# Constant-table load split in two, first norm and transposes pipelined per row tile, and last-row selection matmuls regrouped

A Trainium2 kernel in raw Bass, reviewed for correctness before it was run.

## The reference

~~~python
import math
import jax, jax.numpy as jnp
from jax import lax
import numpy as np
D_MODEL = 1024
BATCH = 1
SEQ = 512
DEPTH = 1
D_MIX = D_MODEL
DA_HEADS = 4
DA_HEAD_DIM = 64
DA_V_DIM = 2 * DA_HEAD_DIM
DA_WIDTH = DA_HEADS * DA_V_DIM
RW_HEAD = 64
RW_WIDTH = D_MIX - DA_WIDTH
RW_HEADS = RW_WIDTH // RW_HEAD
DECAY_LORA = 64
AAA_LORA = 64
GATE_LORA = 128
DA_COLS = 3 * DA_WIDTH
RW_COLS = 3 * RW_WIDTH + DECAY_LORA + AAA_LORA + GATE_LORA
IN_COLS = DA_COLS + RW_COLS
ROPE_THETA = 10000.0
Q_BLOCK = 128
N_EXPERTS = 32
TOP_K = 4
D_FF = D_MODEL
SWIGLU_ALPHA = 1.702
SWIGLU_LIMIT = 7.0
MOE_BLOCK = 128
NORM_EPS = 1e-5
GN_EPS = 64e-5
kernel_name = "hybrid_diffattn_rwkv7_moe"
F32 = jnp.float32
def rmsnorm(x, w):
    x32 = x.astype(F32)
    y = x32 * lax.rsqrt(jnp.mean(x32 * x32, axis=-1, keepdims=True) + NORM_EPS)
    return (y * w.astype(F32)).astype(x.dtype)
def rope_tables(positions):
    inv = ROPE_THETA ** (-jnp.arange(0, DA_HEAD_DIM, 2, dtype=F32) / DA_HEAD_DIM)
    ang = positions.astype(F32)[..., None] * inv
    return jnp.cos(ang), jnp.sin(ang)
def apply_rope(x, cos, sin):
    c = cos[:, :, None, None, :]
    s = sin[:, :, None, None, :]
    x1, x2 = jnp.split(x.astype(F32), 2, axis=-1)
    return jnp.concatenate([x1 * c - x2 * s, x2 * c + x1 * s], axis=-1).astype(x.dtype)
def diff_attention(q, k, v, lam, lam_init, subln_w):
    B, S = q.shape[0], q.shape[1]
    nb = S // Q_BLOCK
    scale = DA_HEAD_DIM ** -0.5
    kt = jnp.transpose(k, (0, 2, 3, 1, 4))
    vt = jnp.transpose(v, (0, 2, 1, 3))
    qb = q.reshape(B, nb, Q_BLOCK, DA_HEADS, 2, DA_HEAD_DIM).transpose(1, 0, 3, 4, 2, 5)
    key_pos = jnp.arange(S)
    def block(args):
        qi, i = args
        s = jnp.einsum('bhcqd,bhckd->bhcqk', qi, kt, preferred_element_type=F32) * scale
        qpos = i * Q_BLOCK + jnp.arange(Q_BLOCK)
        s = jnp.where(key_pos[None, :] <= qpos[:, None], s, -jnp.inf)
        p = jax.nn.softmax(s, axis=-1)
        a = p[:, :, 0] - lam * p[:, :, 1]
        return jnp.einsum('bhqk,bhkd->bhqd', a.astype(vt.dtype), vt)
    o = lax.map(block, (qb, jnp.arange(nb)))
    o = o.transpose(1, 0, 3, 2, 4).reshape(B, S, DA_HEADS, DA_V_DIM)
    o = rmsnorm(o, subln_w) * (1.0 - lam_init)
    return o.reshape(B, S, DA_WIDTH)
def rwkv7_scan(r, w, k, v, kk, a):
    B, S_len, H, N = r.shape
    def step(st, inp):
        r_t, w_t, k_t, v_t, kk_t, a_t = inp
        sa = jnp.einsum('bhvk,bhk->bhv', st, kk_t)
        st = (st * w_t[:, :, None, :]
              - sa[..., None] * (kk_t * a_t)[:, :, None, :]
              + v_t[..., None] * k_t[:, :, None, :])
        y = jnp.einsum('bhvk,bhk->bhv', st, r_t)
        return st, y
    xs = tuple(jnp.moveaxis(t.astype(F32), 1, 0) for t in (r, w, k, v, kk, a))
    st0 = jnp.zeros((B, H, N, N), F32)
    _, y = lax.scan(step, st0, xs)
    return jnp.moveaxis(y, 0, 1)
def rwkv7_group(p, mu, w0, w2, a0, a2, g2, k_k, k_a, r_k, lnx_w, lnx_b):
    B, S = p.shape[0], p.shape[1]
    prev = jnp.pad(p, ((0, 0), (1, 0), (0, 0)))[:, :-1]
    p = p + mu * (prev - p)
    c0, c1, c2 = RW_WIDTH, 2 * RW_WIDTH, 3 * RW_WIDTH
    c3, c4 = c2 + DECAY_LORA, c2 + DECAY_LORA + AAA_LORA
    r, k, v, wd, ad, gd = jnp.split(p, [c0, c1, c2, c3, c4], axis=-1)
    wlog = -jax.nn.softplus(-(w0 + jnp.tanh(wd) @ w2).astype(F32)) - 0.5
    decay = jnp.exp(-jnp.exp(wlog))
    a = jax.nn.sigmoid((a0 + ad @ a2).astype(F32))
    g = jax.nn.sigmoid(gd) @ g2
    heads = lambda t: t.reshape(B, S, RW_HEADS, RW_HEAD)
    kk = heads((k * k_k).astype(F32))
    kk = kk / jnp.maximum(jnp.sqrt(jnp.sum(kk * kk, axis=-1, keepdims=True)), 1e-12)
    k = k.astype(F32) * (1.0 + (a - 1.0) * k_a.astype(F32))
    rh, kh, vh, ah = heads(r.astype(F32)), heads(k), heads(v.astype(F32)), heads(a)
    y = rwkv7_scan(rh, heads(decay), kh, vh, kk, ah)
    mean = jnp.mean(y, axis=-1, keepdims=True)
    var = jnp.mean(jnp.square(y - mean), axis=-1, keepdims=True)
    yn = ((y - mean) * lax.rsqrt(var + GN_EPS)).reshape(B, S, RW_WIDTH)
    yn = yn * lnx_w.astype(F32) + lnx_b.astype(F32)
    bonus = jnp.sum(rh * kh * r_k.astype(F32), axis=-1, keepdims=True) * vh
    out = (yn + bonus.reshape(B, S, RW_WIDTH)) * g.astype(F32)
    return out.astype(p.dtype)
def moe_ffn(h, router_w, router_b, mlp1_w, mlp1_b, mlp2_w, mlp2_b):
    B, S, D = h.shape
    T = B * S
    xf = h.reshape(T, D)
    logits = (xf @ router_w + router_b).astype(F32)
    top_val, top_idx = lax.top_k(logits, TOP_K)
    gates = jax.nn.softmax(top_val, axis=-1)
    M = T * TOP_K
    e_flat = top_idx.reshape(M)
    tok_flat = jnp.arange(M, dtype=jnp.int32) // TOP_K
    gate_flat = gates.reshape(M)
    order = jnp.argsort(e_flat)
    e_s, tok_s, gate_s = e_flat[order], tok_flat[order], gate_flat[order]
    counts = jnp.bincount(e_flat, length=N_EXPERTS)
    start = jnp.cumsum(counts) - counts
    padded = (counts + MOE_BLOCK - 1) // MOE_BLOCK * MOE_BLOCK
    pend = jnp.cumsum(padded)
    pstart = pend - padded
    dest = pstart[e_s] + (jnp.arange(M) - start[e_s])
    P = M + N_EXPERTS * MOE_BLOCK
    row_tok = jnp.full((P,), T, jnp.int32).at[dest].set(tok_s)
    row_gate = jnp.zeros((P,), F32).at[dest].set(gate_s)
    nblk = P // MOE_BLOCK
    blk_expert = jnp.minimum(jnp.searchsorted(pend, jnp.arange(nblk) * MOE_BLOCK, side='right'), N_EXPERTS - 1)
    x_pad = jnp.concatenate([xf, jnp.zeros((1, D), xf.dtype)], axis=0)
    def block(args):
        toks, e = args
        xb = x_pad[toks]
        gu = xb @ mlp1_w[e] + mlp1_b[e]
        gate, up = gu[..., ::2], gu[..., 1::2]
        gate = jnp.minimum(gate, SWIGLU_LIMIT)
        up = jnp.clip(up, -SWIGLU_LIMIT, SWIGLU_LIMIT)
        act = (up + 1.0) * gate * jax.nn.sigmoid(SWIGLU_ALPHA * gate)
        return act @ mlp2_w[e] + mlp2_b[e]
    y = lax.map(block, (row_tok.reshape(nblk, MOE_BLOCK), blk_expert)).reshape(P, D)
    y = (y.astype(F32) * row_gate[:, None]).astype(h.dtype)
    out = jnp.zeros((T + 1, D), h.dtype).at[row_tok].add(y)[:T]
    return out.reshape(B, S, D)
def setup_inputs(seed: int = 0) -> dict:
    key = jax.random.key(seed)
    ks = jax.random.split(key, 32)
    L = DEPTH
    nrm = lambda k, shape, scale: jax.random.normal(k, shape, F32) * scale
    uni = lambda k, shape, lo, hi: jax.random.uniform(k, shape, F32, lo, hi)
    return {
        'x': nrm(ks[0], (BATCH, SEQ, D_MODEL), 1.0),
        'positions': jnp.broadcast_to(jnp.arange(SEQ, dtype=jnp.int32), (BATCH, SEQ)),
        'attn_norm_w': 1.0 + nrm(ks[1], (L, D_MODEL), 0.02),
        'w_in': nrm(ks[2], (L, D_MODEL, IN_COLS), D_MODEL ** -0.5),
        'shift_mu': uni(ks[3], (L, RW_COLS), 0.0, 1.0),
        'lambda_q1': nrm(ks[4], (L, DA_HEAD_DIM), 0.1),
        'lambda_k1': nrm(ks[5], (L, DA_HEAD_DIM), 0.1),
        'lambda_q2': nrm(ks[6], (L, DA_HEAD_DIM), 0.1),
        'lambda_k2': nrm(ks[7], (L, DA_HEAD_DIM), 0.1),
        'subln_w': 1.0 + nrm(ks[8], (L, DA_V_DIM), 0.02),
        'rw_w0': uni(ks[9], (L, RW_WIDTH), -6.0, 0.0),
        'rw_w2': nrm(ks[10], (L, DECAY_LORA, RW_WIDTH), 0.1 * DECAY_LORA ** -0.5),
        'rw_a0': nrm(ks[11], (L, RW_WIDTH), 0.5),
        'rw_a2': nrm(ks[12], (L, AAA_LORA, RW_WIDTH), AAA_LORA ** -0.5),
        'rw_g2': nrm(ks[13], (L, GATE_LORA, RW_WIDTH), GATE_LORA ** -0.5),
        'rw_k_k': 0.85 + nrm(ks[14], (L, RW_WIDTH), 0.02),
        'rw_k_a': 1.0 + nrm(ks[15], (L, RW_WIDTH), 0.02),
        'rw_r_k': nrm(ks[16], (L, RW_HEADS, RW_HEAD), 0.1),
        'rw_lnx_w': 1.0 + nrm(ks[17], (L, RW_WIDTH), 0.02),
        'rw_lnx_b': nrm(ks[18], (L, RW_WIDTH), 0.01),
        'w_out': nrm(ks[19], (L, D_MIX, D_MODEL), D_MIX ** -0.5),
        'ffn_norm_w': 1.0 + nrm(ks[20], (L, D_MODEL), 0.02),
        'router_w': nrm(ks[21], (L, D_MODEL, N_EXPERTS), D_MODEL ** -0.5),
        'router_b': nrm(ks[22], (L, N_EXPERTS), 0.01),
        'mlp1_w': nrm(ks[23], (L, N_EXPERTS, D_MODEL, 2 * D_FF), D_MODEL ** -0.5),
        'mlp1_b': nrm(ks[24], (L, N_EXPERTS, 2 * D_FF), 0.01),
        'mlp2_w': nrm(ks[25], (L, N_EXPERTS, D_FF, D_MODEL), D_FF ** -0.5),
        'mlp2_b': nrm(ks[26], (L, N_EXPERTS, D_MODEL), 0.01),
        'final_norm_w': 1.0 + nrm(ks[27], (D_MODEL,), 0.02),
    }
def reference(x, positions, attn_norm_w, w_in, shift_mu, lambda_q1, lambda_k1, lambda_q2, lambda_k2,
              subln_w, rw_w0, rw_w2, rw_a0, rw_a2, rw_g2, rw_k_k, rw_k_a, rw_r_k, rw_lnx_w, rw_lnx_b,
              w_out, ffn_norm_w, router_w, router_b, mlp1_w, mlp1_b, mlp2_w, mlp2_b, final_norm_w):
    B, S = x.shape[0], x.shape[1]
    cos, sin = rope_tables(positions)
    for l in range(DEPTH):
        h = rmsnorm(x, attn_norm_w[l])
        p = h @ w_in[l]
        q, k, v, p_rw = jnp.split(p, [DA_WIDTH, 2 * DA_WIDTH, 3 * DA_WIDTH], axis=-1)
        q = apply_rope(q.reshape(B, S, DA_HEADS, 2, DA_HEAD_DIM), cos, sin)
        k = apply_rope(k.reshape(B, S, DA_HEADS, 2, DA_HEAD_DIM), cos, sin)
        v = v.reshape(B, S, DA_HEADS, DA_V_DIM)
        lam_init = 0.8 - 0.6 * math.exp(-0.3 * l)
        lam = (jnp.exp(jnp.sum(lambda_q1[l].astype(F32) * lambda_k1[l].astype(F32)))
               - jnp.exp(jnp.sum(lambda_q2[l].astype(F32) * lambda_k2[l].astype(F32))) + lam_init)
        o_da = diff_attention(q, k, v, lam, lam_init, subln_w[l])
        o_rw = rwkv7_group(p_rw, shift_mu[l], rw_w0[l], rw_w2[l], rw_a0[l], rw_a2[l], rw_g2[l],
                           rw_k_k[l], rw_k_a[l], rw_r_k[l], rw_lnx_w[l], rw_lnx_b[l])
        x = x + jnp.concatenate([o_da, o_rw.astype(o_da.dtype)], axis=-1) @ w_out[l]
        h = rmsnorm(x, ffn_norm_w[l])
        x = x + moe_ffn(h, router_w[l], router_b[l], mlp1_w[l], mlp1_b[l], mlp2_w[l], mlp2_b[l])
    return rmsnorm(x, final_norm_w)
_drawn_inputs = setup_inputs
def setup_inputs(seed=0):
    import zlib
    import numpy as np
    out = dict(_drawn_inputs(seed))
    spreads = {}
    factors = {'rw_w2': 4.49,
     'rw_k_k': 3.197,
     'rw_k_a': 3.497,
     'rw_lnx_w': 3.203,
     'rw_lnx_b': 4.143,
     'mlp1_b': 8.0,
     'mlp2_b': 8.0,
     'final_norm_w': 3.118}
    for name, (base, spread) in spreads.items():
        noise = np.random.default_rng([zlib.crc32(name.encode()), seed]).standard_normal(out[name].shape)
        drawn = base * np.exp(spread * noise) if base else spread * noise
        out[name] = __import__('jax').numpy.asarray(drawn.astype(out[name].dtype))
    for name, factor in factors.items():
        out[name] = (out[name] * factor).astype(out[name].dtype)
    return out
~~~

## The kernel before

This version passed the check below.

Parts that the change does not touch are left out, as marked.

~~~python
from contextlib import ExitStack
import numpy as np
import concourse.bass as bass
from concourse import mybir
F32 = mybir.dt.float32
F32R = mybir.dt.float32r
I32 = mybir.dt.int32
U32 = mybir.dt.uint32
ALU = mybir.AluOpType
ACT = mybir.ActivationFunctionType
AX = mybir.AxisListType
P = 128
D = 1024
S = 512
NT = S // P
KT = D // P
IN_TILES = 26
HEADS = 4
CH = 64
NCH = S // CH
LEVELS = (2, 4, 8, 16, 32)
NORM_EPS = 1e-5
GN_EPS = 64e-5
LAM_INIT = 0.8 - 0.6 * 1.0
E_HALF = float(np.exp(-0.5))
EXPERTS = 32
TURNS = EXPERTS + 1
INDEXED = EXPERTS + 2
SUMMED = 3
SELECTED = SUMMED + 1
SCATTERED = EXPERTS - 2
LAST_ROWS = (0, 3, 1, 2)
PIECES = 12
DOWN = 4
STREAM = EXPERTS * PIECES
RAW = 6
RING = 4
SIG_MAX = float(1.0 / (1.0 + np.exp(-1.702 * 7.0)))
ROUNDS = S // P
BIG = 4096.0
NPAR = 10
NEG = -1e30
def constant_tables():
    p = np.arange(P)[:, None]
    c = np.arange(P)[None, :]
    same = p // CH == c // CH
    r, k = p % CH, np.arange(CH)[None, :]
    m1 = (r < k).astype(np.float32)
    m2 = (r <= k).astype(np.float32)
    level = [((r // (2 * b) == k // (2 * b)) & ((r // b) % 2 == 1) & ((k // b) % 2 == 0)) for b in LEVELS]
    pair = r // 2 == k // 2
    t = np.arange(S)[None, :]
    inv = (np.float32(10000.0) ** (-np.arange(0, 64, 2, dtype=np.float32) / np.float32(64))).astype(np.float32)
    parts = {
        "ident": p == c,
        "mask_m1": m1,
        "mask_b2": -m2,
        "mask_k": np.concatenate([m1, m2], 1),
        "level1": np.concatenate([pair & (r % 2 == 1) & (k % 2 == 0), pair & (r % 2 == 0) & (k % 2 == 1)], 1),
        "levels": np.concatenate(level, 1),
        "stack": p % CH == np.arange(CH)[None, :],
        "heads": same,
        "swap": p == (c ^ 32),
        "causal": np.where(c > p, NEG, 0.0),
        "center": (p == c) - same / CH,
        "reset": np.broadcast_to(t % CH != 0, (P, S)),
        "before": p < c,
        "ones": np.ones((P, P)),
        "slot": np.broadcast_to(c, (P, P)),
        "token": np.arange(NT)[None, :] * P + p,
        "spare": S + p,
        "experts": np.broadcast_to(np.arange(EXPERTS)[None, :], (P, EXPERTS)),
        "pick": (p % EXPERTS) == np.arange(TURNS)[None, :],
        "inv": inv[np.arange(P) % 32][:, None],
        "sign": np.where(np.arange(P)[:, None] % 64 < 32, -1.0, 1.0),
        "eps": np.full((P, 1), NORM_EPS),
        "gn_eps": np.full((P, 1), GN_EPS),
    }
    at, out, n = {}, [], 0
    for name, a in parts.items():
        a = np.asarray(a, np.float32)
        at[name] = (n, n + a.shape[1])
        n += a.shape[1]
        out.append(a)
    return np.ascontiguousarray(np.concatenate(out, 1)), at
class Steps:
    def __init__(self, sem, names):
        self.sem, self.names, self.next = sem, list(names), 0
    def step(self, name):
# ... lines 90 to 98 left out
def build_program(nc, d, out):
    _, at = constant_tables()
    with ExitStack() as top:
        def sb(stack, name, shape, dt=F32):
            return stack.enter_context(nc.sbuf_tensor(name, shape, dt))
        def sem(name):
            return top.enter_context(nc.semaphore(name))
        psum = top.enter_context(nc.psum_tensor("psum", [P, 8, 512], F32))
# ... lines 107 to 115 left out
        h2_dram = nc.dram_tensor("h2_rows", (S, D), F32, kind="Internal").ap()
        sum_dram = nc.dram_tensor("sum_rows", (S + P, D), F32, kind="Internal").ap()
        list_dram = nc.dram_tensor("slot_lists", (S * EXPERTS, 2), F32, kind="Internal").ap()
# ... lines 119 to 137 left out
ORDER = ([24, 25, 16, 12, 20]
         + [n for j in range(HEADS) for n in [j, 4 + j, 8 + j] + ([17 + j, 13 + j, 21 + j] if j < HEADS - 1 else [])])
LEAD = 5
# ... lines 141 to 144 left out
MIX_PE = (["lora_w", "lora_a", "kk_sum", "lora_g", "mb", "t_kappa", "t_beta", "t0_0", "t0_1", "mk", "x0_0", "x0_1"]
# ... lines 146 to 149 left out
          + ["wu0", "wu1", "q", "chunk", "a_turn3", "z1", "z2", "o3", "z3", "z4", "z5", "y_in", "z6", "o_turn", "y", "y_sum"])
MIX_ACT = (["sig_w", "kk_sq", "sig_a", "exps", "kk_log", "kk_norm", "grow", "keep", "gate", "e_kappa", "e_beta"]
           + ["exp0", "v_major", "a_major0", "o_copy0", "exp1", "e_khat", "a_major1", "o_copy1", "exp2", "e_v", "a_major2", "o_copy2"]
           + ["e_akv", "exp3", "e_wu0", "e_wu1", "a_major3", "o_copy3", "o_log", "o_rs", "o_n", "gain", "y_sq", "y_log", "y_rs"])
MIX_DVE = (["mix_k", "kk0", "lsum", "mix_r", "mix_v", "kk",
            "kappa", "b", "beta", "rhat", "kmod", "khat"]
           + [f"{a}{h}" for h in range(2) for a in ("x1a", "x1b", "ea")]
           + ["et0_0", "et0_1", "rk", "qc", "kc", "ex0_0", "ex0_1", "qs", "ks", "et1_0", "et1_1", "q", "k", "ex1_0", "ex1_1",
              "ek0", "ek1", "max0"]
           + [n for lv in range(2, 5) for n in [f"et{lv}_0", f"et{lv}_1"] + [f"{a}{lv - 2}" for a in ("rl", "nl", "a")]
              + [f"ex{lv}_0", f"ex{lv}_1"] + [[], [], ["er"], ["bon", "shade"], []][lv] + [f"max{lv - 1}"]]
           + ["rl3", "nl3", "a3", "eg", "eh", "e_q"] + [f"z{c}" for c in range(1, 8)]
           + ["o_out", "y_n", "ot1", "ot2"])
def front(nc, d, sb, sem, st, g, con, ident, psum, bank):
    cst, cols, stat, o_t = (g[k] for k in ("cst", "cols", "stat", "o_t"))
    s_cst, s_cols, s_lam, s_pos = sem("cst_loaded"), sem("cols_loaded"), sem("lam_loaded"), sem("pos_loaded")
    s_x = [sem(f"x_loaded{t}") for t in range(NT)]
    s_w = [sem(f"w_in_loaded{u}") for u in range(2)]
    s_sq, s_sd, s_rstd, s_xn = sem("x_squared"), sem("x_deviation"), sem("x_rstd"), sem("x_normed")
    s_xt, s_hh, s_hl = sem("x_turned"), sem("h_hi"), sem("h_lo")
    s_whi, s_wlo, s_prod, s_out = sem("w_hi"), sem("w_lo"), sem("projected"), sem("p_copied")
    s_zero, s_rope, s_lam1, s_ang = sem("p_zeroed"), sem("rope_steps"), sem("lam_steps"), sem("angles_done")
    s_trig, s_lex, s_lora, s_set, s_set2 = sem("trig_done"), sem("lam_exp"), sem("lora_loaded"), sem("mix_set"), sem("mix_set2")
    s_ready = sem("lora_inputs_ready")
    s_swapped = sem("rope_halves_swapped")
    s_empty, s_emptied = sem("empty_lists_ready"), sem("slot_lists_emptied")
    s_rest, s_part_out = sem("less_and_masks_ready"), sem("own_parts_copied")
    PE = Steps(sem("mix_tensor_steps"), MIX_PE)
    AC = Steps(sem("mix_scalar_steps"), MIX_ACT)
    DV = Steps(sem("mix_vector_steps"), MIX_DVE)
    pall = sb(st, "pall", [P, 6, S + 1])
# ... lines 181 to 236 left out
    empty = o_t[:, 2 * HEADS - 1, 0:S // 2].rearrange("p (r w) -> p r w", w=2)
    block = st.enter_context(nc.Block())
    def tile_bank(n):
        return bank(n % 2 if n < LEAD else 4 + n % 2)
    def tile_of(group, shift=1):
        return pall[:, group, shift:shift + S]
    def less(j, n):
        return rest[:, j * NPAR + n:j * NPAR + n + 1]
    def chunks(a):
        return a.rearrange("p (c k) -> p c k", k=CH)
    def par(j, n):
        return cols[:, first + j * NPAR + n:first + j * NPAR + n + 1]
    @block.sync
    def _(sp):
        for t in range(NT):
            sp.dma_start(work[:, t, :], x_v[:, t, :]).then_inc(s_x[t], 16)
        sp.dma_start(cst[:], d["cst"]).then_inc(s_cst, 16)
        for n in range(IN_TILES):
            if n >= 2:
                sp.wait_ge(s_wlo, n - 1)
            sp.dma_start(w_raw[:, n % 2], w_v[:, :, ORDER[n] * P:(ORDER[n] + 1) * P]).then_inc(s_w[n % 2], 16)
            if n == 2:
                sp.dma_start(lj[:, 0].rearrange("p j n -> p (j n)"), d["w2a2"]).then_inc(s_lora, 16)
                sp.dma_start(lj[:, 1].rearrange("p j n -> p (j n)"), d["g2"]).then_inc(s_lora, 16)
    @block.gpsimd
    def _(pool):
        nc.gpsimd.dma_start(cols[:], d["cols"]).then_inc(s_cols, 16)
        nc.gpsimd.dma_start(posi[:], d["positions"].to_broadcast([P, S])).then_inc(s_pos, 16)
        nc.gpsimd.dma_start(lam[:].rearrange("p a b -> p (a b)"), d["lam"].to_broadcast([P, 256])).then_inc(s_lam, 16)
        nc.gpsimd.memset(zz[:, 0, :], 0.0)
        nc.gpsimd.memset(pe_[:, :, 0:1], 1.0)
        nc.gpsimd.memset(pall[:, :, 0:1], 0.0).then_inc(s_zero, 1)
        pool.wait_ge(s_zero, 1)
        pool.wait_ge(s_cst, 16)
        pool.wait_ge(s_pos, 16)
        step = 0
# ... lines 273 to 310 left out
    def _(act):
        def split(n):
            act.wait_ge(s_w[n % 2], 16 * (n // 2 + 1))
            if n >= 3:
                act.wait_ge(s_prod, n - 2)
            nc.scalar.activation(w_hi[:, n % 3], w_raw[:, n % 2], ACT.Copy).then_inc(s_whi, 1)
        def copy_out(n):
            act.wait_ge(s_prod, n + 1)
            m = place_of(n)
            if n >= 2 and m >= 3:
                nc.scalar.activation(tile_of(m), tile_bank(n), ACT.Copy)
                nc.scalar.activation(rkv[:, m - 3, :], tile_bank(n), ACT.Copy, scale=less((n - 2) // 6, m - 3)).then_inc(s_out, 1)
            else:
                nc.scalar.activation(tile_of(m), tile_bank(n), ACT.Copy, scale=0.125 if n >= 2 and m == 0 else 1.0).then_inc(s_out, 1)
        def logs_and_exponents():
            nc.scalar.add_instruction(mybir.InstLoadActFuncSet(name=nc.get_next_instruction_name(), ins=[], outs=[], act_func_set_id=6))
        squares = (wu[:].rearrange("p h t c -> p (h t c)"), rh[:].rearrange("p h t c -> p (h t c)"),
                   rkv[:, 0:2, :].rearrange("p a s -> p (a s)"), w3[:, 0:2, :].rearrange("p a s -> p (a s)"))
        for t in range(NT):
            act.wait_ge(s_x[t], 16)
            last = nc.scalar.activation(squares[t], work[:, t, :], ACT.Square, accum_out=stat[:, t:t + 1])
        last.then_inc(s_sq, 1)
        act.wait_ge(s_sq, 1)
        act.wait_ge(s_set2, 1)
        nc.scalar.activation(stat[:, 4:8], stat[:, 0:4], ACT.Sqrt, bias=stat[:, 63:64], scale=1.0 / D).then_inc(s_sd, 1)
        act.wait_ge(s_cols, 16)
        act.wait_ge(s_zero, 1)
        split(0)
        split(1)
        for k in range(KT):
            act.wait_ge(s_xt, k + 1)
            nc.scalar.activation(h_hi[:, k, :], bank(k), ACT.Copy, scale=cols[:, k:k + 1]).then_inc(s_hh, 1)
        split(2)
        copy_out(0)
        split(3)
        copy_out(1)
        split(4)
        act.wait_ge(s_set, 2)
        act.sem_inc(AC.sem, AC.ahead())
        nc.scalar.activation(wa[0:64], sq[0:64], ACT.Tanh)
# ... lines 351 to 361 left out
        act.wait_ge(s_lam1, 2)
        nc.scalar.activation(stat[:, 18:20], stat[:, 16:18], ACT.Exp).then_inc(s_lex, 1)
        for j in range(HEADS):
            more = j < HEADS - 1
# ... lines 366 to 376 left out
            def output_copied(i):
# ... lines 378 to 380 left out
                nc.scalar.activation(sc[:, 0, 0:P], bank(7, 0, P), ACT.Square, scale=share,
                                     accum_out=ast[:, 24 + i:25 + i]).then_inc(AC.sem, AC.step(f"o_copy{i}"))
            act.wait_ge(PE.sem, PE.reached(j, "lora_w"))
            nc.scalar.activation(sg_w[:], bank(2), ACT.Sigmoid, bias=par(j, 3)).then_inc(AC.sem, AC.step("sig_w"))
            act.wait_ge(DV.sem, DV.reached(j, "mix_k"))
            nc.scalar.activation(sq[:], k_, ACT.Square, scale=par(j, 5)).then_inc(AC.sem, AC.step("kk_sq"))
            act.wait_ge(PE.sem, PE.reached(j, "lora_a"))
            nc.scalar.activation(aa[:], bank(3), ACT.Sigmoid, bias=par(j, 4)).then_inc(AC.sem, AC.step("sig_a"))
            logs_and_exponents()
            act.wait_ge(DV.sem, DV.reached(j, "lsum"))
            nc.scalar.activation(p_after, chunks(lsum), ACT.Exp, scale=-E_HALF).then_inc(AC.sem, AC.step("exps"))
            act.wait_ge(PE.sem, PE.reached(j, "kk_sum"))
            nc.scalar.activation(sq[:], bank(7), ACT.Ln).then_inc(AC.sem, AC.step("kk_log"))
            act.wait_ge(AC.sem, AC.reached(j, "kk_log"))
            nc.scalar.activation(sq[:], sq[:], ACT.Exp, scale=-0.5).then_inc(AC.sem, AC.step("kk_norm"))
            nc.scalar.activation(pi_[:], lsum, ACT.Exp, scale=E_HALF).then_inc(AC.sem, AC.step("grow"))
            nc.scalar.activation(khat[:], aa[:], ACT.Identity, scale=par(j, 6), bias=less(j, 6)).then_inc(AC.sem, AC.step("keep"))
            act.wait_ge(PE.sem, PE.reached(j, "lora_g"))
            nc.scalar.activation(gate[:], bank(6), ACT.Copy).then_inc(AC.sem, AC.step("gate"))
# ... lines 400 to 406 left out
            act.wait_ge(PE.sem, PE.reached(j, "t_beta"))
            nc.scalar.activation(bn[:].rearrange("p a b -> p (a b)"), bank(7), ACT.Copy, scale=-1.0).then_inc(AC.sem, AC.step("e_beta"))
            if more:
                split(n0 + 3)
# ... lines 411 to 442 left out
            act.wait_ge(AC.sem, AC.reached(j, f"o_copy{NT - 1}"))
            nc.scalar.activation(ast[:, 28:32], ast[:, 24:28], ACT.Ln, bias=con("eps"), scale=1.0 / P).then_inc(AC.sem, AC.step("o_log"))
            act.wait_ge(AC.sem, AC.reached(j, "o_log"))
            nc.scalar.activation(ast[:, 20:24], ast[:, 28:32], ACT.Exp, scale=-0.5).then_inc(AC.sem, AC.step("o_rs"))
            act.wait_ge(AC.sem, AC.reached(j, "o_rs"))
            for i in range(NT):
                last = nc.scalar.activation(on[:, i * P:(i + 1) * P], on[:, i * P:(i + 1) * P], ACT.Copy, scale=ast[:, 20 + i:21 + i])
            last.then_inc(AC.sem, AC.step("o_n"))
            if more:
                copy_out(n0 + 4)
                split(n0 + 7)
            act.wait_ge(DV.sem, DV.reached(j, "shade"))
            nc.scalar.activation(gate[:], gate[:], ACT.Copy, scale=par(j, 8)).then_inc(AC.sem, AC.step("gain"))
            act.wait_ge(PE.sem, PE.reached(j, "y"))
            nc.scalar.activation(ysq[:].rearrange("p (c n) -> p c n", c=2), psum[:, 0:2, 0:256], ACT.Square).then_inc(AC.sem, AC.step("y_sq"))
            if more:
                copy_out(n0 + 5)
            act.wait_ge(PE.sem, PE.reached(j, "y_sum"))
            nc.scalar.activation(yr[:], bank(7), ACT.Ln, bias=con("gn_eps"), scale=1.0 / CH).then_inc(AC.sem, AC.step("y_log"))
            act.wait_ge(AC.sem, AC.reached(j, "y_log"))
            nc.scalar.activation(yr[:], yr[:], ACT.Exp, scale=-0.5).then_inc(AC.sem, AC.step("y_rs"))
    @block.vector
    def _(dve):
        def split(n):
            dve.wait_ge(s_whi, n + 1)
            nc.vector.tensor_tensor(w_lo[:, n % 3], w_raw[:, n % 2], w_hi[:, n % 3].bitcast(F32), ALU.subtract).then_inc(s_wlo, 1)
        nc.vector.memset(stat[:, 63:64], NORM_EPS).then_inc(s_set2, 1)
        dve.wait_ge(s_sd, 1)
        nc.vector.reciprocal(stat[:, 8:12], stat[:, 4:8]).then_inc(s_rstd, 1)
        dve.wait_ge(s_rstd, 1)
        for t in range(NT):
            nc.vector.tensor_scalar(work[:, t, :], work[:, t, :], stat[:, 8 + t:9 + t], None, ALU.mult).then_inc(s_xn, 1)
        split(0)
        split(1)
        for k in range(KT):
            dve.wait_ge(s_hh, k + 1)
            nc.vector.scalar_tensor_tensor(h_lo[:, k, :], bank(k), cols[:, k:k + 1], h_hi[:, k, :].bitcast(F32),
                                           ALU.mult, ALU.subtract).then_inc(s_hl, 1)
        split(2)
        nc.vector.tensor_scalar(rest[:], cols[:, first:first + HEADS * NPAR], -1.0, 1.0, ALU.mult, ALU.add).then_inc(s_rest, 1)
        nc.vector.tensor_copy(masks[:, 0, :], ident)
        nc.vector.tensor_copy(masks[:, 1, :], con("causal")).then_inc(s_rest, 1)
        dve.wait_ge(s_lam, 16)
        for n in range(2):
            if n:
                dve.wait_ge(s_lam1, n)
            nc.vector.tensor_tensor_reduce(lamp[:], lam[:, 2 * n, :], lam[:, 2 * n + 1, :], 1.0, 0.0, ALU.mult, ALU.add,
                                           stat[:, 16 + n:17 + n]).then_inc(s_lam1, 1)
        for n, dst in ((0, sq), (1, aa)):
            split(3 + n)
            dve.wait_ge(s_out, n + 1)
            nc.vector.tensor_tensor(w3[:, n, :], tile_of(n, 0), tile_of(n), ALU.subtract).then_inc(s_set2, 1)
            dve.wait_ge(s_set2, n + 2)
            nc.vector.scalar_tensor_tensor(dst[:], w3[:, n, :], cols[:, KT + n:KT + n + 1], tile_of(n),
                                           ALU.mult, ALU.add).then_inc(s_set, 1)
        split(5)
# ... lines 499 to 502 left out
        for j in range(HEADS):
# ... lines 504 to 512 left out
            def weights(i):
                n = (i + 1) * P
                share, other = ast[:, 32 + 2 * i:34 + 2 * i], ast[:, 40 + i:41 + i]
                dve.wait_ge(AC.sem, AC.reached(j, f"exp{i}"))
                nc.vector.reciprocal(share, ast[:, 8 + 2 * i:10 + 2 * i]).then_inc(DV.sem, DV.step(f"rl{i}"))
                own(f"rl{i}")
                nc.vector.scalar_tensor_tensor(other, ast[:, 8 + 2 * i:9 + 2 * i], stat[:, 21:22], share[:, 1:2], ALU.mult,
# ... lines 520 to 611 left out
            if not j:
                dve.wait_ge(s_lex, 1)
                nc.vector.tensor_tensor(stat[:, 20:21], stat[:, 19:20], stat[:, 18:19], ALU.subtract).then_inc(s_lam1, 1)
                dve.wait_ge(s_lam1, 4)
                nc.vector.tensor_scalar(stat[:, 21:22], stat[:, 20:21], -LAM_INIT, None, ALU.add).then_inc(s_lam1, 1)
                dve.wait_ge(s_lam1, 5)
            level_masked(2)
# ... lines 619 to 663 left out
            dve.wait_ge(PE.sem, PE.reached(j, "o_turn"))
            nc.vector.tensor_scalar(o_t[:, j, :], bank(6), cols[:, first + HEADS * NPAR:first + 1 + HEADS * NPAR], 1.0 - LAM_INIT,
                                    ALU.mult, ALU.mult).then_inc(DV.sem, DV.step("o_out"))
            dve.wait_ge(AC.sem, AC.reached(j, "y_rs"))
            nc.vector.tensor_tensor(kk.rearrange("p (t c k) -> p c t k", c=2, k=CH), psum[:, 0:2, 0:256].rearrange("p c (t k) -> p c t k", k=CH),
                                    yr[:].rearrange("p (c t k) -> p c t k", c=2, k=CH), ALU.mult).then_inc(DV.sem, DV.step("y_n"))
            own("y_n")
            nc.vector.tensor_tensor(kk, kk, gate[:], ALU.mult).then_inc(DV.sem, DV.step("ot1"))
            own("ot1")
            if j == HEADS - 1:
                dve.wait_ge(s_emptied, 16)
            nc.vector.tensor_tensor(o_t[:, HEADS + j, :], kk, bonus, ALU.add).then_inc(DV.sem, DV.step("ot2"))
    @block.tensor
    def _(pe):
        pe.wait_ge(s_cst, 16)
        pe.wait_ge(s_xn, NT)
        for k in range(KT):
            for t in range(NT):
                last = nc.tensor.transpose(bank(k, t * P, t * P + P), work[:, t, k * P:(k + 1) * P], ident)
            last.then_inc(s_xt, 1)
        def tile(n, a=0, b=KT):
            if a == 0:
                pe.wait_ge(s_wlo, n + 1)
                if n >= 2 and n not in (LEAD, LEAD + 1):
                    pe.wait_ge(s_out, n - 1)
            o = tile_bank(n)
            for k in range(a, b):
                if n == 0:
                    pe.wait_ge(s_hl, max(k + 1, 2))
                for m, (w, h) in enumerate(((w_hi, h_hi), (w_hi, h_lo), (w_lo, h_hi))):
                    last = nc.tensor.matmul(o, w[:, n % 3, k, :], h[:, k, :], start=k == 0 and m == 0, stop=k == KT - 1 and m == 2)
            if b == KT:
                last.then_inc(s_prod, 1)
        for n in range(LEAD):
            tile(n)
# ... lines 699 to 920 left out
def output_and_route(nc, d, sb, sem, st, g, con, ident, psum, bank):
# ... lines 922 to 975 left out
    def flat(t):
        return psum[:, 2 * t:2 * t + 2, :].rearrange("p b n -> p (b n)")
    def route_sync(sp):
        for k in range(KT):
            sp.dma_start(wo[:, k, :], w_v[:, k, :]).then_inc(s_w[k], 16)
        for t in range(NT):
            sp.dma_start(x[:, t, :], d["x"][0, t * P:(t + 1) * P, :]).then_inc(s_xr, 16)
        for n in range(4):
            sp.dma_start(bias_raw[32 * n:32 * n + 32, :], d["mlp1_b"][0][:, (n // 2) * D:(n // 2 + 1) * D]).then_inc(s_bl, 16)
        for n in range(4):
            sp.dma_start(down_raw[32 * n:32 * n + 32, :], d["mlp2_b"][0]).then_inc(s_dl, 16)
        sp.wait_ge(s_bias, 3)
        for p in range(RAW):
            if p == 1:
                sp.wait_ge(s_store, 16 * NT)
                sp.wait_ge(s_log, NT)
            if p == 3:
                sp.wait_ge(g["s_gath"], 16)
            sp.dma_start(raw[:, p].rearrange("p r n -> p (r n)"), gate_up_rows(d, 0, p)).then_inc(g["s_raw"][p], 16)
    def route_gpsimd(pool):
        nc.gpsimd.dma_start(fw[:], d["ffn_norm_w"].to_broadcast([P, D])).then_inc(s_fw, 16)
        nc.gpsimd.dma_start(rw[:], d["router_w"][0].rearrange("(p k) e -> p k e", p=P)).then_inc(s_rw, 16)
        nc.gpsimd.dma_start(rb[:], d["router_b"].to_broadcast([P, EXPERTS])).then_inc(s_rw, 16)
        nc.gpsimd.dma_start(scale[:], d["ffn_norm_w"].rearrange("a (p k) -> p (a k)", p=P)).then_inc(s_rw, 16)
        nc.gpsimd.tensor_copy(before, con("before"))
        nc.gpsimd.tensor_copy(ones, con("ones"))
# ... lines 1002 to 1013 left out
    def route_scalar(act):
# ... lines 1015 to 1018 left out
        act.wait_ge(s_bup, 1)
        nc.scalar.activation(bias[:], bias_raw, ACT.Copy).then_inc(s_bh, 1)
        act.wait_ge(s_dl, 64)
        nc.scalar.activation(down_b[:], down_raw, ACT.Copy).then_inc(s_dh, 1)
        act.wait_ge(s_wl, KT)
        def square(t):
            act.wait_ge(s_x2, t + 1)
            nc.scalar.activation(h2[:, t, :], x[:, t, :], ACT.Square, accum_out=stat[:, 24 + t:25 + t]).then_inc(s_ss, 1)
        def root(t):
            act.wait_ge(s_ss, t + 1)
            nc.scalar.activation(stat[:, 28 + t:29 + t], stat[:, 24 + t:25 + t], ACT.Sqrt, bias=con("eps"), scale=1.0 / D).then_inc(s_sd, 1)
        def deviation(t):
            square(t)
            root(t)
        def copied(t):
            act.wait_ge(s_turn, t + 1)
            nc.scalar.activation(x2t[:, :, t * P:(t + 1) * P], flat(t).rearrange("p (k c) -> p k c", c=P), ACT.Copy).then_inc(s_xt, 1)
        deviation(0)
        deviation(1)
# ... lines 1038 to 1053 left out
    def route_vector(dve):
# ... lines 1055 to 1065 left out
        for rows in (slice(32, 64), slice(96, 128)):
            nc.vector.tensor_tensor(bias[rows, :], bias_raw[rows, :], bias[rows, :].bitcast(F32), ALU.subtract).then_inc(s_bias, 1)
        dve.wait_ge(s_dh, 1)
        rows = slice(2 * EXPERTS, 4 * EXPERTS)
        nc.vector.tensor_tensor(down_b[rows, :], down_raw[rows, :], down_b[rows, :].bitcast(F32), ALU.subtract).then_inc(s_bias, 1)
        dve.wait_ge(s_rw, 48)
        nc.vector.tensor_tensor(rwf[:], rw[:], scale[:].rearrange("p (k a) -> p k a", a=1).to_broadcast([P, KT, EXPERTS]), ALU.mult).then_inc(s_rwf, 1)
        n = 0
        def chain(ins):
# ... lines 1075 to 1085 left out
        def rstd(t):
            dve.wait_ge(s_sd, t + 1)
            nc.vector.reciprocal(stat[:, 32 + t:33 + t], stat[:, 28 + t:29 + t]).then_inc(s_rs, 1)
            dve.wait_ge(s_rs, t + 1)
        def normed(t):
            nc.vector.scalar_tensor_tensor(h2[:, t, :], x[:, t, :], stat[:, 32 + t:33 + t], fw[:], ALU.mult, ALU.mult).then_inc(s_h2, 1)
        def choose(t):
            dve.wait_ge(s_log, t + 1)
            chain(nc.vector.scalar_tensor_tensor(lg[:, t, :], bank(t, 0, EXPERTS), stat[:, 32 + t:33 + t], rb[:], ALU.mult, ALU.add))
# ... lines 1095 to 1160 left out
    def route_tensor(pe):
# ... lines 1162 to 1191 left out
        for k in range(KT):
# ... lines 1193 to 1195 left out
            if k == 3:
                pe.wait_ge(s_xt, 2)
                logits(0, range(KT))
            if k == 4:
                logits(1, range(KT))
        pe.wait_ge(s_xt, 3)
        logits(2, range(5))
        turn(3)
# ... lines 1204 to 1234 left out
def experts(nc, d, sb, sem, st, g, route, con, ident, psum, bank, out):
# ... lines 1236 to 1292 left out
    @block.sync
    def _(sp):
        def load(r, b, p):
            slot = raw_slot(b, p)
            sp.wait_ge(s_lo, r * STREAM + (place(b, p) + 1))
            src = down_rows(d, b - 2, p) if p < DOWN else gate_up_rows(d, b, p - DOWN)
            sp.dma_start(raw[:, slot].rearrange("p r n -> p (r n)"), src).then_inc(s_raw[slot], 16)
        def rest(r):
            for p in range(DOWN + RAW, PIECES):
# ... lines 1302 to 1310 left out
            for n, t in enumerate(LAST_ROWS):
                sp.wait_ge(s_o, r * NT + (n + 1))
                sp.dma_start(out[0, t * P:(t + 1) * P, :], final[t][:]).then_inc(s_out, 16)
        route["sync"](sp)
        rest(0)
        with sp.Fori(1, ROUNDS) as r:
            flag = sp.value_load(flags[0:1, bass.ds(r, 1)])
            with sp.If(flag == 1):
                for p in range(DOWN, DOWN + RAW):
                    load(r, 0, p)
                rest(r)
                sp.wait_ge(s_out, (r * NT + NT) * 16)
                sp.sem_inc(s_part, 1)
        sp.wait_ge(s_out, NT * 16)
    @block.gpsimd
    def _(pool):
# ... lines 1327 to 1335 left out
        def gather(r, m):
# ... lines 1337 to 1346 left out
            nc.gpsimd.indirect_dma_start(xg[:], None, g["h2_dram"], bass.IndirectOffsetOnAxis(gath_i[:, 0:1], 0),
                                         bounds_check=S - 1, oob_is_err=False).then_inc(s_gath, 16)
        def prepare(r, e):
            pool.sem_inc(s_part, 1)
# ... lines 1351 to 1363 left out
        def run(r):
            def place_slots(ts):
                for t in ts:
                    for k in range(4):
                        nc.gpsimd.indirect_dma_start(g["list_dram"], bass.IndirectOffsetOnAxis(g["row_i"][:, t, k:k + 1], 0), g["entry"][:, t, k, :], None,
                                                     bounds_check=S * EXPERTS - 1, oob_is_err=False).then_inc(s_placed, 16)
            gather(r, 0)
            gather(r, 1)
# ... lines 1372 to 1406 left out
    def _(act):
# ... lines 1408 to 1417 left out
        def sigmoid(r, e, b, p):
            act.wait_ge(s_used, r * STREAM + (place(b, p) + 1 + RING))
            act.wait_ge(s_act, r * EXPERTS + (e + 1))
            act.wait_ge(s_x, r * EXPERTS + (e + 2))
            nc.scalar.activation(sg[:], pairs(e)[:, :, 0], ACT.Sigmoid, scale=1.702).then_inc(s_sig, 1)
        def a_hi(r, e, h, from_bank=2):
            act.wait_ge(s_ta, (r * EXPERTS + e) * 2 + (h + 2))
            nc.scalar.activation(ah[:, 4 * h:4 * h + 4, :].rearrange("p a b -> p (a b)"), bank(from_bank), ACT.Copy).then_inc(s_ah, 1)
        def y_out(r, e, b):
            act.wait_ge(s_used, r * STREAM + (place(b, DOWN - 1) + 1 + RING))
            act.wait_ge(s_this, r * SCATTERED + (e + 1))
            act.wait_ge(s_stored, r * SCATTERED + (e + 1))
            nc.scalar.activation(ys[:], psum[:, 0:2, :].rearrange("p b n -> p (b n)"), ACT.Copy, scale=this_g[:, 0:1]).then_inc(s_y, 1)
        def pick_bias(r, m):
            nc.scalar.activation(pick[:], con("pick")[:, bass.ds(m, 1)].to_broadcast([P, P]), ACT.Copy).then_inc(s_pick, 1)
# ... lines 1433 to 1454 left out
        def run(r):
# ... lines 1456 to 1494 left out
            split(r, b + 1, 3)
            nc.scalar.activation(y_hi[0], psum[:, 0:2, :].rearrange("p b n -> p (b n)"), ACT.Copy, scale=gate_last[0]).then_inc(s_y, 1)
            act.wait_ge(s_st, r * 2 + 2)
            nc.scalar.activation(sel_t[1], bank(6), ACT.Copy).then_inc(s_selt, 1)
            act.wait_ge(s_used, r * STREAM + (STREAM + RING))
            nc.scalar.activation(y_hi[1], psum[:, 4:6, :].rearrange("p b n -> p (b n)"), ACT.Copy, scale=gate_last[1]).then_inc(s_y, 1)
            nc.scalar.activation(stat[:, 52:53], con("eps"), ACT.Sqrt)
            for n, t in enumerate(LAST_ROWS):
                act.wait_ge(s_add, r * NT + (n + 1))
                nc.scalar.activation(final[t][:], x[:, t, :], ACT.Square, accum_out=stat[:, 40 + t:41 + t]).then_inc(s_ss, 1)
                act.wait_ge(s_ss, r * NT + (n + 1))
                nc.scalar.activation(stat[:, 44 + t:45 + t], stat[:, 40 + t:41 + t], ACT.Sqrt, bias=con("eps"), scale=1.0 / D).then_inc(s_sd, 1)
        def again(r):
            act.wait_ge(s_out, r * NT * 16)
# ... lines 1509 to 1511 left out
    def _(dve):
# ... lines 1513 to 1572 left out
        def run(r):
# ... lines 1574 to 1625 left out
            def y_rest(n, first):
                dve.wait_ge(s_y, r * EXPERTS + (EXPERTS + n))
                nc.vector.scalar_tensor_tensor(y_lo[n], psum[:, first:first + 2, :].rearrange("p b n -> p (b n)"), gate_last[n],
                                               y_hi[n].bitcast(F32), ALU.mult, ALU.subtract).then_inc(s_yl, 1)
            dve.wait_ge(s_used, r * STREAM + (place(b + 1, 0) + 1 + RING))
            y_rest(0, 0)
            y_rest(1, 4)
            def finish(n):
                t = LAST_ROWS[n]
                dve.wait_ge(s_sd, r * NT + (n + 1))
                nc.vector.reciprocal(stat[:, 48 + t:49 + t], stat[:, 44 + t:45 + t]).then_inc(s_rs, 1)
                if not n:
                    dve.wait_ge(s_fw, r * 16 + 16)
                dve.wait_ge(s_rs, r * NT + (n + 1))
                nc.vector.scalar_tensor_tensor(final[t][:], x[:, t, :], stat[:, 48 + t:49 + t], fw[:], ALU.mult, ALU.mult).then_inc(s_o, 1)
            for n, t in enumerate(LAST_ROWS):
                dve.wait_ge(s_hot, r * NT + (n + 1))
                dve.wait_ge(s_row[t], r * 16 + 16)
                nc.vector.tensor_tensor(x[:, t, :], psum[:, last_banks[t]:last_banks[t] + 2, :].rearrange("p b n -> p (b n)"), x[:, t, :],
# ... lines 1645 to 1653 left out
    def _(pe):
# ... lines 1655 to 1757 left out
        def run(r):
# ... lines 1759 to 1785 left out
            for p in range(DOWN):
# ... lines 1787 to 1790 left out
                down_piece(r, b + 1, p, 4)
                if p == 0:
                    pe.wait_ge(s_sel31, r + 1)
                    turn_choice(6)
            def down_bias(t):
                for c in range(2):
                    nc.tensor.matmul(bank(last_banks[t] + c), turned[:, t * P:(t + 1) * P], down_b[:, c * 512:(c + 1) * 512],
                                     start=True, stop=False)
            def choose(t, n, y, stop):
                for c in range(2):
                    last = nc.tensor.matmul(bank(last_banks[t] + c), sel_t[n][:, t * P:(t + 1) * P], y[n][:, c * 512:(c + 1) * 512],
                                            start=False, stop=stop)
                return last
            pe.wait_ge(s_blank, r + 1)
            pe.wait_ge(s_selt, r * 2 + 2)
            down_bias(LAST_ROWS[0])
            down_bias(LAST_ROWS[1])
            pe.wait_ge(s_y, r * EXPERTS + EXPERTS)
            pe.wait_ge(s_yl, r * 2 + 1)
            down_bias(LAST_ROWS[2])
            for t in LAST_ROWS[:3]:
                choose(t, 0, y_hi, False)
                choose(t, 0, y_lo, False)
            pe.wait_ge(s_y, r * EXPERTS + (EXPERTS + 1))
            for t in LAST_ROWS[:3]:
                choose(t, 1, y_hi, False)
            pe.wait_ge(s_yl, r * 2 + 2)
            for t in LAST_ROWS[:3]:
                choose(t, 1, y_lo, True).then_inc(s_hot, 1)
            t = LAST_ROWS[3]
            down_bias(t)
            choose(t, 0, y_hi, False)
            choose(t, 0, y_lo, False)
            choose(t, 1, y_hi, False)
            choose(t, 1, y_lo, True).then_inc(s_hot, 1)
        rounds(pe, run)
def kernel(x, positions, attn_norm_w, w_in, shift_mu, lambda_q1, lambda_k1, lambda_q2, lambda_k2, subln_w, rw_w0, rw_w2,
           rw_a0, rw_a2, rw_g2, rw_k_k, rw_k_a, rw_r_k, rw_lnx_w, rw_lnx_b, w_out, ffn_norm_w, router_w, router_b,
           mlp1_w, mlp1_b, mlp2_w, mlp2_b, final_norm_w):
    import concourse.bacc as bacc
    from concourse.bass_utils import run_bass_kernel_spmd as run
    def col(a):
        return np.asarray(a).reshape(-1, P).T
    mu = col(shift_mu)
    per_pair = [mu[:, 0:4], mu[:, 4:8], mu[:, 8:12]] + [col(a) for a in (rw_w0, rw_a0, rw_k_k, rw_k_a, rw_r_k, rw_lnx_w, rw_lnx_b)]
    pairs = np.stack(per_pair, 2).reshape(P, HEADS * NPAR)
    tables, _ = constant_tables()
    arrays = {
        "x": x, "positions": positions, "w_in": w_in, "w_out": w_out, "router_w": router_w, "router_b": router_b,
        "mlp1_w": mlp1_w, "mlp1_b": mlp1_b, "mlp2_w": mlp2_w, "mlp2_b": mlp2_b, "ffn_norm_w": ffn_norm_w,
# ... lines 1841 to 1843 left out
        "w2a2": np.concatenate([np.asarray(rw_w2)[0], np.asarray(rw_a2)[0]], 0), "g2": np.asarray(rw_g2)[0],
        "cst": tables,
    }
    nc = bacc.Bacc("TRN2", target_bir_lowering=False, num_devices=1)
    feed, d = {}, {}
    for name, a in arrays.items():
        a = np.ascontiguousarray(a)
        feed[f"in_{name}"] = a
        d[name] = nc.dram_tensor(f"in_{name}", a.shape, mybir.dt.from_np(a.dtype), kind="ExternalInput").ap()
    out = nc.dram_tensor("out_0", (1, S, D), F32, kind="ExternalOutput").ap()
# ... lines 1854 to 1856 left out
~~~

## The change

The front of the kernel should start sooner. Only the identity and the rope frequencies are loaded first, the other constants follow behind the first weight tiles, and each 128-row tile of `x` goes through square, root, reciprocal, scaling and transposes on its own instead of waiting for all four. A tiny early `Sqrt` brings the activation table in before the data arrives. At the end of the experts, the matmuls that combine the last two experts are grouped per output row tile, so each tile is handed to the final norm as early as possible.

~~~diff
--- before.py
+++ after.py
@@ -52,8 +52,9 @@
     t = np.arange(S)[None, :]
     inv = (np.float32(10000.0) ** (-np.arange(0, 64, 2, dtype=np.float32) / np.float32(64))).astype(np.float32)
     parts = {
         "ident": p == c,
+        "inv": inv[np.arange(P) % 32][:, None],
         "mask_m1": m1,
         "mask_b2": -m2,
         "mask_k": np.concatenate([m1, m2], 1),
         "level1": np.concatenate([pair & (r % 2 == 1) & (k % 2 == 0), pair & (r % 2 == 0) & (k % 2 == 1)], 1),
@@ -70,9 +71,8 @@
         "token": np.arange(NT)[None, :] * P + p,
         "spare": S + p,
         "experts": np.broadcast_to(np.arange(EXPERTS)[None, :], (P, EXPERTS)),
         "pick": (p % EXPERTS) == np.arange(TURNS)[None, :],
-        "inv": inv[np.arange(P) % 32][:, None],
         "sign": np.where(np.arange(P)[:, None] % 64 < 32, -1.0, 1.0),
         "eps": np.full((P, 1), NORM_EPS),
         "gn_eps": np.full((P, 1), GN_EPS),
     }
@@ -161,8 +161,9 @@
            + ["rl3", "nl3", "a3", "eg", "eh", "e_q"] + [f"z{c}" for c in range(1, 8)]
            + ["o_out", "y_n", "ot1", "ot2"])
 def front(nc, d, sb, sem, st, g, con, ident, psum, bank):
     cst, cols, stat, o_t = (g[k] for k in ("cst", "cols", "stat", "o_t"))
+    s_cst_rest = sem("rest_of_cst_loaded")
     s_cst, s_cols, s_lam, s_pos = sem("cst_loaded"), sem("cols_loaded"), sem("lam_loaded"), sem("pos_loaded")
     s_x = [sem(f"x_loaded{t}") for t in range(NT)]
     s_w = [sem(f"w_in_loaded{u}") for u in range(2)]
     s_sq, s_sd, s_rstd, s_xn = sem("x_squared"), sem("x_deviation"), sem("x_rstd"), sem("x_normed")
@@ -248,11 +249,14 @@
         return cols[:, first + j * NPAR + n:first + j * NPAR + n + 1]
     @block.sync
     def _(sp):
         for t in range(NT):
+            if not t:
+                sp.dma_start(cst[:, 0:P + 1], d["cst"][:, 0:P + 1]).then_inc(s_cst, 16)
             sp.dma_start(work[:, t, :], x_v[:, t, :]).then_inc(s_x[t], 16)
-        sp.dma_start(cst[:], d["cst"]).then_inc(s_cst, 16)
         for n in range(IN_TILES):
+            if n == 2:
+                sp.dma_start(cst[:, P + 1:], d["cst"][:, P + 1:]).then_inc(s_cst_rest, 16)
             if n >= 2:
                 sp.wait_ge(s_wlo, n - 1)
             sp.dma_start(w_raw[:, n % 2], w_v[:, :, ORDER[n] * P:(ORDER[n] + 1) * P]).then_inc(s_w[n % 2], 16)
             if n == 2:
@@ -325,15 +329,15 @@
         def logs_and_exponents():
             nc.scalar.add_instruction(mybir.InstLoadActFuncSet(name=nc.get_next_instruction_name(), ins=[], outs=[], act_func_set_id=6))
         squares = (wu[:].rearrange("p h t c -> p (h t c)"), rh[:].rearrange("p h t c -> p (h t c)"),
                    rkv[:, 0:2, :].rearrange("p a s -> p (a s)"), w3[:, 0:2, :].rearrange("p a s -> p (a s)"))
+        act.wait_ge(s_set2, 1)
+        nc.scalar.activation(stat[:, 62:63], stat[:, 63:64], ACT.Sqrt)
         for t in range(NT):
             act.wait_ge(s_x[t], 16)
-            last = nc.scalar.activation(squares[t], work[:, t, :], ACT.Square, accum_out=stat[:, t:t + 1])
-        last.then_inc(s_sq, 1)
-        act.wait_ge(s_sq, 1)
-        act.wait_ge(s_set2, 1)
-        nc.scalar.activation(stat[:, 4:8], stat[:, 0:4], ACT.Sqrt, bias=stat[:, 63:64], scale=1.0 / D).then_inc(s_sd, 1)
+            nc.scalar.activation(squares[t], work[:, t, :], ACT.Square, accum_out=stat[:, t:t + 1]).then_inc(s_sq, 1)
+            act.wait_ge(s_sq, t + 1)
+            nc.scalar.activation(stat[:, 4 + t:5 + t], stat[:, t:t + 1], ACT.Sqrt, bias=stat[:, 63:64], scale=1.0 / D).then_inc(s_sd, 1)
         act.wait_ge(s_cols, 16)
         act.wait_ge(s_zero, 1)
         split(0)
         split(1)
@@ -466,12 +470,12 @@
         def split(n):
             dve.wait_ge(s_whi, n + 1)
             nc.vector.tensor_tensor(w_lo[:, n % 3], w_raw[:, n % 2], w_hi[:, n % 3].bitcast(F32), ALU.subtract).then_inc(s_wlo, 1)
         nc.vector.memset(stat[:, 63:64], NORM_EPS).then_inc(s_set2, 1)
-        dve.wait_ge(s_sd, 1)
-        nc.vector.reciprocal(stat[:, 8:12], stat[:, 4:8]).then_inc(s_rstd, 1)
-        dve.wait_ge(s_rstd, 1)
         for t in range(NT):
+            dve.wait_ge(s_sd, t + 1)
+            nc.vector.reciprocal(stat[:, 8 + t:9 + t], stat[:, 4 + t:5 + t]).then_inc(s_rstd, 1)
+            dve.wait_ge(s_rstd, t + 1)
             nc.vector.tensor_scalar(work[:, t, :], work[:, t, :], stat[:, 8 + t:9 + t], None, ALU.mult).then_inc(s_xn, 1)
         split(0)
         split(1)
         for k in range(KT):
@@ -479,8 +483,9 @@
             nc.vector.scalar_tensor_tensor(h_lo[:, k, :], bank(k), cols[:, k:k + 1], h_hi[:, k, :].bitcast(F32),
                                            ALU.mult, ALU.subtract).then_inc(s_hl, 1)
         split(2)
         nc.vector.tensor_scalar(rest[:], cols[:, first:first + HEADS * NPAR], -1.0, 1.0, ALU.mult, ALU.add).then_inc(s_rest, 1)
+        dve.wait_ge(s_cst_rest, 16)
         nc.vector.tensor_copy(masks[:, 0, :], ident)
         nc.vector.tensor_copy(masks[:, 1, :], con("causal")).then_inc(s_rest, 1)
         dve.wait_ge(s_lam, 16)
         for n in range(2):
@@ -675,13 +680,14 @@
             nc.vector.tensor_tensor(o_t[:, HEADS + j, :], kk, bonus, ALU.add).then_inc(DV.sem, DV.step("ot2"))
     @block.tensor
     def _(pe):
         pe.wait_ge(s_cst, 16)
-        pe.wait_ge(s_xn, NT)
-        for k in range(KT):
-            for t in range(NT):
+        for t in range(NT):
+            pe.wait_ge(s_xn, t + 1)
+            for k in range(KT):
                 last = nc.tensor.transpose(bank(k, t * P, t * P + P), work[:, t, k * P:(k + 1) * P], ident)
-            last.then_inc(s_xt, 1)
+                if t == NT - 1:
+                    last.then_inc(s_xt, 1)
         def tile(n, a=0, b=KT):
             if a == 0:
                 pe.wait_ge(s_wlo, n + 1)
                 if n >= 2 and n not in (LEAD, LEAD + 1):
@@ -1802,28 +1808,25 @@
                                             start=False, stop=stop)
                 return last
             pe.wait_ge(s_blank, r + 1)
             pe.wait_ge(s_selt, r * 2 + 2)
-            down_bias(LAST_ROWS[0])
-            down_bias(LAST_ROWS[1])
             pe.wait_ge(s_y, r * EXPERTS + EXPERTS)
             pe.wait_ge(s_yl, r * 2 + 1)
-            down_bias(LAST_ROWS[2])
-            for t in LAST_ROWS[:3]:
+            for t in LAST_ROWS[:2]:
+                down_bias(t)
                 choose(t, 0, y_hi, False)
                 choose(t, 0, y_lo, False)
             pe.wait_ge(s_y, r * EXPERTS + (EXPERTS + 1))
-            for t in LAST_ROWS[:3]:
+            pe.wait_ge(s_yl, r * 2 + 2)
+            for t in LAST_ROWS[:2]:
                 choose(t, 1, y_hi, False)
-            pe.wait_ge(s_yl, r * 2 + 2)
-            for t in LAST_ROWS[:3]:
                 choose(t, 1, y_lo, True).then_inc(s_hot, 1)
-            t = LAST_ROWS[3]
-            down_bias(t)
-            choose(t, 0, y_hi, False)
-            choose(t, 0, y_lo, False)
-            choose(t, 1, y_hi, False)
-            choose(t, 1, y_lo, True).then_inc(s_hot, 1)
+            for t in LAST_ROWS[2:]:
+                down_bias(t)
+                choose(t, 0, y_hi, False)
+                choose(t, 0, y_lo, False)
+                choose(t, 1, y_hi, False)
+                choose(t, 1, y_lo, True).then_inc(s_hot, 1)
         rounds(pe, run)
 def kernel(x, positions, attn_norm_w, w_in, shift_mu, lambda_q1, lambda_k1, lambda_q2, lambda_k2, subln_w, rw_w0, rw_w2,
            rw_a0, rw_a2, rw_g2, rw_k_k, rw_k_a, rw_r_k, rw_lnx_w, rw_lnx_b, w_out, ffn_norm_w, router_w, router_b,
            mlp1_w, mlp1_b, mlp2_w, mlp2_b, final_norm_w):
~~~

## The check

The check is the build for the chip, then a run in the instruction-level simulator with its race detector on. The run must end, and the outputs must be finite and agree with the reference within bounds. The ways it can end:

A. it passes
B. a data race: two accesses to the same memory (SBUF, PSUM or DRAM) that nothing orders, a PSUM bank conflict among them
C. a semaphore race: a wait that different increments can meet, or an increment or clear that is not ordered with a wait and can change what the wait sees
D. deadlock or hang: instructions wait on each other for ever, whether the build finds the cycle, the simulator stops, or the run times out
E. NaN or inf turns up in an output or on the way
F. wrong values: finite, but they differ from the reference by more than the check allows
G. a read of memory that was never written or still holds another tile's data, or an access out of bounds
H. the build refuses the kernel: no space, an operand or instruction that the hardware rules do not allow, or a check of the builder such as low-precision accumulation
I. the chip stops the program with an error

## The review, before the run

**Split constant table.** This is the riskiest part, because `s_cst` now covers only columns 0–128. `ident` is 128 wide and `inv` is column 128, so `cst[:, 0:P + 1]` holds exactly those two. The remainder arrives under `s_cst_rest`. Each engine's readers of the remainder need an order:
- DVE: `dve.wait_ge(s_cst_rest, 16)` stands before `con("causal")`. The DVE work shown before it uses no constant from the table.
- PE: transposes need only `ident`. The lead tiles then wait for `s_wlo` up to 5. DVE issues `split(3)` and `split(4)` after its `s_cst_rest` wait, so everything PE does after the lead tiles is ordered transitively.
- ACT: its omitted middle and its `con("eps")` reads follow `act.wait_ge(s_set, 2)`, and DVE increments `s_set` only after that wait.
- GpSimd: it still waits only for `s_cst`. Its early angle work needs `inv`, which was moved for it. If an omitted Pool line reads `sign`, `spare` or `slot` before a wait on ACT or DVE work, that read is unordered. Use after `s_trig` would be safe. This place deserves the least trust.

The offsets come from `constant_tables()` itself, so moving `inv` keeps `con` and the host table consistent. The one-column shift keeps fp32 alignment.

**Sync queue.** The second table DMA is issued at `n == 2`, before `sp.wait_ge(s_wlo, n - 1)`. DVE's wait for it therefore cannot form a cycle with the weight ring. The two DMAs write disjoint columns, and each has its own semaphore that reaches 16 once.

**Norm chain.** The counts per tile are `s_sq` t+1, `s_sd` t+1, `s_rstd` t+1 and `s_xn` t+1, each from one engine in order and ending at 4.
- ACT waits for its own accumulator before the root, and DVE waits for its own reciprocal before using it as a scalar.
- DVE overwrites `work[:, t, :]` only after `s_sd` reaches t+1, which follows ACT's `Square` read of that tile.
- ACT reading tile t+1 and PE reading tile t touch other slices.
- The `stat` columns t, 4+t, 8+t, 62 and 63 are disjoint. The early `Sqrt` reads column 63 after `s_set2` reaches 1, which DVE's first instruction provides. No visible line uses column 62.

**Transposes.** The loop is now t-major. Bank k receives columns `t*P` in the same order as before, and `s_xt` is incremented only at `t == NT - 1`, in k order. When ACT sees k+1, bank k is complete and PE is writing later banks. These are transposes, so clearing written-bits loses no sum. `tile(0)` still waits for `s_hl` before reusing banks 0 and 1.

**Tail.** Each output row's banks still receive bias, `y_hi[0]`, `y_lo[0]`, `y_hi[1]`, `y_lo[1]`. There is one `start=True` first and `stop` last, so the numbers do not change.
- The first two biases move later, past `s_y` and `s_yl`. Neither the ACT nor the DVE producer of those waits on `s_hot` or on the biases, so there is no cycle.
- `y_hi[0]` and `y_lo[0]` come from banks 0–1, and `y_hi[1]` and `y_lo[1]` from banks 4–5. The third and fourth rows now start after `s_y` of `EXPERTS + 1` and `s_yl` of 2, so both regions are evacuated before any reuse.
- `s_hot` rises four times per round in `LAST_ROWS` order, matching DVE's `r * NT + (n + 1)`.
- `final[t]` of the first three rows is written while PE still reads `down_b`, `turned`, `sel_t` and `y`. The passing version already had that overlap with its fourth row, so no new alias is exposed.

**Build.** One extra semaphore is created. The visible list is well under the 256 that the Trainium skill's overview page gives per NeuronCore, though the omitted functions cannot be counted fully. The DMA slices and activation forms are ordinary.

Moving `inv` forward suggests that the Pool reads were examined, and all visible paths close.

Chances: A 0.70, B 0.16, C 0.01, D 0.03, E 0.01, F 0.03, G 0.04, H 0.02, I 0.00.

Forecast: A

## The result

The version passed the check. It also gave the right result on a Trainium2 chip.

## Which parts matter

Each of these was run through the same check:

- the change without its part at lines 252 to 335 (from `sp.dma_start(work[:, t, :], x_v[:, t, :]).then_inc(s_x[t], 16)`) of the kernel before: deadlocked ("DeadlockException: Deadlock detected! / simulate(): machine quiescent with 62 timeline(s) still parked — deadlock: /   core 0 I-1458: parked on DeviceAcquire { device: Engine { engine: PE, component: WAIT_STAGE }, role: OTHER, parts: DeviceParts { mask: 65535, mode: 0 } }")
- the change without its part at lines 470 to 474 (from `dve.wait_ge(s_sd, 1)`) of the kernel before: read memory that it had not written, or went out of bounds ("RuntimeError: Attempt to read data for sbuf tensor stat (id: 8) accessed memory that's partially uninitialized")
- the change without its part at lines 483 to 683 (from `nc.vector.tensor_copy(masks[:, 0, :], ident)`) of the kernel before: passed the check

## Why

**Norm chain.** Each of the four trips has its own count. ACT ends a trip with one `s_sd` increment, DVE opens it with `dve.wait_ge(s_sd, t + 1)`, and `s_rstd` and `s_xn` follow in step up to 4. DVE overwrites `work[:, t, :]` only after `s_sd` reaches t+1, and ACT raises it there only after `act.wait_ge(s_sq, t + 1)`, so the `Square` has finished reading that tile.

Two runs show how tightly the ACT and DVE parts are coupled.

- With the old DVE part, `dve.wait_ge(s_sd, 1)` passes after one root. The reciprocal then reads `stat[:, 4:8]`, of which only column 4 is sure to be written. The run stopped on `stat` being "partially uninitialized".
- With the old sync and ACT part, ACT's code holds one `s_sd` increment, and it comes before `split(0)` and the `s_xt` waits. DVE's trip 0 passes; trip 1 waits for 2, ahead of its second `s_xn` increment. PE transposes tile 0 and then waits for `s_xn` of 2. ACT, past its only `s_sd` increment, comes to wait for `s_xt` of 1, which PE gives only in its last trip. No instruction ahead can raise `s_sd`. The run deadlocked; the message shows I-1458 parked on the PE's wait stage and names no semaphore. In that variant `s_cst_rest` has no increment either, so DVE would have stopped there later.

**Transposes.** Bank k is complete only after the trip with `t == NT - 1`, and only that trip increments `s_xt`, in k order, to 8. ACT therefore reads bank k while PE writes later banks. An increment on every transpose would raise `s_xt` with most of bank 0 still unwritten. One increment per `t` would stop at 4, while ACT waits up to `k + 1` = 8. Neither slip was run.

**Split constants.** `cst[:, 0:P + 1]` holds exactly `ident` (128 columns) and `inv` (column 128), because the table puts `inv` second. In its old place `inv` would belong to the remainder. GpSimd's visible lines wait on `s_cst` and not on `s_cst_rest`, so its angle work, which is among the omitted lines, could then have read `inv` before it arrived (not run). The remainder is issued at `n == 2`, before `sp.wait_ge(s_wlo, n - 1)`, so DVE's wait for it cannot close a cycle with the weight ring.

Taking out `dve.wait_ge(s_cst_rest, 16)`, together with the t-major transposes, still passed. The check thus found nothing wrong without that wait. One possible reason is in the code: DVE's `split(2)` stands before the mask copies and waits for `s_whi` of 3. ACT's third `split` waits for `s_w[0]` of 32, and the second 16 belong to a weight DMA issued after the remainder on the same queue. The Trainium skill's DMA page says each engine's increment lands after that engine's earlier writes, so this orders the two if both transfers use all 16 engines. Whether the simulator passed for this reason is not settled.

**Tail.** Every output bank still gets its bias with `start=True` first, then `y_hi[0]`, `y_lo[0]`, `y_hi[1]`, `y_lo[1]`. The last two rows now start after `s_y` of `EXPERTS + 1` and `s_yl` of 2, so both partial results are copied out before their banks can be reused. `s_hot` still rises four times a round in `LAST_ROWS` order. Moving a bias of the last two rows ahead of the `s_y` and `s_yl` waits could overwrite a result not yet copied out, if `last_banks`, which is not printed, gives that row the result's banks (not run). The version before issued the first two rows' biases ahead of those waits and passed. No run isolates the tail.

## On a chip

A simulator pass leaves open how DMA completions fall in time, and the Trainium skill's DMA page says completion is not FIFO per issuing engine. This version also gave the right result on a Trainium2 chip; the variant without the `s_cst_rest` wait has no chip run shown, so there the order rests on the engine-count argument alone.

## The review in hindsight

The forecast was right. The deciding step was the count "`s_sq` t+1, `s_sd` t+1, `s_rstd` t+1 and `s_xn` t+1, each from one engine in order and ending at 4"; the two failing variants break exactly that match.

The review hung the ordering of the constants on DVE's `s_cst_rest` wait ("everything PE does after the lead tiles is ordered transitively"), and that argument holds for this version. It did not mention that DVE's `split(2)`, just before, already depends on a weight DMA issued after the remainder on the same queue, which may be why the variant without the wait passed.

The one real flaw is that it closed the Pool question with "Moving `inv` forward suggests that the Pool reads were examined", which is a guess about intent and not an ordering. The 0.16 kept for B was a fair price for that gap.

## What to carry to other kernels

When one step over all tiles becomes one step per tile, move the producer's increments, the consumer's thresholds and the consumer's slice together; here, changing one engine and not the other gave a deadlock one way and an uninitialized read the other. When a load is split over two semaphores, list every reader of the second part and name the wait that covers it. A variant that passes without a wait does not show the wait is idle on the chip: look for another chain, and check whether it rests on DMA completion order.
